# A change to a kernel

A Trainium2 kernel in Tile. Each change is traced through the code before it is run; then its result is given, and at the end why.

## The inputs

From the reference program:

~~~python
D_MODEL = 1024
BATCH = 1
SEQ = 1024
DEPTH = 1
DEC_BATCH = 1
DEC_SEQ = 32
PAST_LEN = 512
CHUNK = 64
H_A = 4
DK_A = 128
DV_A = 256
GATE_RANK = 16
GATE_TAU = 16.0
H_B = 8
HD_B = 64
BAND_CHUNKS = 8
REL_CLIP = 128
D_FF = 2816
CONV_W = 3
PLE_DIM = 256
EPS = 1e-6
QK_A = H_A * DK_A
V_A = H_A * DV_A
W_B = H_B * HD_B
REACH = BAND_CHUNKS * CHUNK
IN_SIZES = (QK_A, QK_A, V_A, V_A, GATE_RANK, W_B, W_B, W_B, D_MODEL, D_MODEL)
N_IN = sum(IN_SIZES)
kernel_name = 'hybrid_gla_chunkband_stream_step'
_drawn_inputs = setup_inputs
def setup_inputs(seed: int = 0) -> dict:
    key = jax.random.key(seed)
    ks = iter(jax.random.split(key, 32))
    nrm = lambda shape, scale: scale * jax.random.normal(next(ks), shape, jnp.float32)
    gain = lambda shape: 1.0 + nrm(shape, 0.01)
    lc = min(REACH, PAST_LEN)
    return {
        'x_prompt': nrm((BATCH, SEQ, D_MODEL), 1.0),
        'x_sample': nrm((DEC_BATCH, DEC_SEQ, D_MODEL), 1.0),
        'cache_attn_k': nrm((DEPTH, DEC_BATCH, lc, H_B, HD_B), 1.0),
        'cache_attn_v': nrm((DEPTH, DEC_BATCH, lc, H_B, HD_B), 1.0),
        'state_gla': nrm((DEPTH, DEC_BATCH, H_A, DK_A, DV_A), 1.0),
        'state_conv': nrm((DEPTH, DEC_BATCH, CONV_W - 1, D_FF), 1.0),
        'p_prompt': nrm((DEPTH, BATCH, SEQ, PLE_DIM), 1.0),
        'p_sample': nrm((DEPTH, DEC_BATCH, DEC_SEQ, PLE_DIM), 1.0),
        'g_pre_mix': gain((DEPTH, D_MODEL)),
        'w_in': nrm((DEPTH, D_MODEL, N_IN), D_MODEL ** -0.5),
        'w_a2': nrm((DEPTH, GATE_RANK, QK_A), GATE_RANK ** -0.5),
        'b_a2': nrm((DEPTH, QK_A), 0.1),
        'g_gla': gain((DEPTH, V_A)),
        'rel_bias': nrm((DEPTH, H_B, 2 * REL_CLIP + 1), 0.1),
        'w_br_a': nrm((DEPTH, V_A, D_MODEL), V_A ** -0.5),
        'w_br_b': nrm((DEPTH, W_B, D_MODEL), W_B ** -0.5),
        'w_out': nrm((DEPTH, D_MODEL, D_MODEL), D_MODEL ** -0.5),
        'g_post_mix': gain((DEPTH, D_MODEL)),
        'g_pre_ffn': gain((DEPTH, D_MODEL)),
        'w_up': nrm((DEPTH, D_MODEL, 2 * D_FF), D_MODEL ** -0.5),
        'conv_w': nrm((DEPTH, CONV_W, D_FF), CONV_W ** -0.5),
        'conv_b': nrm((DEPTH, D_FF), 0.02),
        'w_down': nrm((DEPTH, D_FF, D_MODEL), D_FF ** -0.5),
        'g_post_ffn': gain((DEPTH, D_MODEL)),
        'g_pre_ple': gain((DEPTH, D_MODEL)),
        'w_ple_gate': nrm((DEPTH, D_MODEL, D_MODEL), D_MODEL ** -0.5),
        'w_ple': nrm((DEPTH, PLE_DIM, D_MODEL), PLE_DIM ** -0.5),
        'g_post_ple': gain((DEPTH, D_MODEL)),
    }
def setup_inputs(seed=0):
    import zlib
    import numpy as np
    out = dict(_drawn_inputs(seed))
    spreads = {}
    factors = {'g_pre_mix': 3.649,
     'g_gla': 36.903,
     'rel_bias': 19.592,
     'g_post_mix': 35.787,
     'g_pre_ffn': 32.343,
     'conv_b': 21.021,
     'g_post_ffn': 196.482,
     'g_pre_ple': 193.336,
     'g_post_ple': 200.0,
     'cache_attn_k': 8.0,
     'cache_attn_v': 8.0,
     'state_conv': 4.205}
    for name, (base, spread) in spreads.items():
        noise = np.random.default_rng([zlib.crc32(name.encode()), seed]).standard_normal(out[name].shape)
        drawn = base * np.exp(spread * noise) if base else spread * noise
        out[name] = __import__('jax').numpy.asarray(drawn.astype(out[name].dtype))
    for name, factor in factors.items():
        out[name] = (out[name] * factor).astype(out[name].dtype)
    return out
~~~

## The kernel

This version passes the check below.

~~~python
import numpy as np
import concourse.bass as bass
import concourse.bacc as bacc
import concourse.tile as tile
from concourse import mybir
from concourse.bass_utils import run_bass_kernel_spmd
from concourse.masks import make_identity
F32 = mybir.dt.float32
F32R = mybir.dt.float32r
U8 = mybir.dt.uint8
AF = mybir.ActivationFunctionType
ALU = mybir.AluOpType
P = 128
D = 1024
KT = 8
NP = 1024
NS = 32
T = NP + NS
CW = 352
NC = 3
DFF = 2816
FT = 22
EPS = 1e-6
TAU = 16.0
NEG = -3.0e38
G_PRE_MIX, G_GLA, G_POST_MIX, G_PRE_FFN, G_POST_FFN, G_PRE_PLE, G_POST_PLE = range(0, 56, 8)
B_A2, CONV_W, CONV_B = 56, 60, 126
N_VEC = 148
Q0, K0, V0, R0, QB0, KB0, VB0, GA0, GB0 = 0, 4, 8, 16, 24, 28, 32, 36, 44
BAND_GATES = (0, 1, 1, 3)
GLA_GATES = (3, 3, 3, 2)
def emit(tc, a):
    nc = tc.nc
    ve, ac, po, pe, dma = nc.vector, nc.scalar, nc.gpsimd, nc.tensor, nc.sync
    uid = [0]
    def nm(s):
        uid[0] += 1
        return f"{s}_{uid[0]}"
    def pool(name, bufs=1, side="left"):
        return tc.alloc_tile_pool(name=name, bufs=bufs, side=side, reuse_waits="tile")
    def tl(p, shape, dt=F32, tag=None, bufs=None):
        tag = tag or nm("t")
        kw = {} if bufs is None else {"bufs": bufs}
        return p.tile(list(shape), dt, name=nm(tag), tag=tag, **kw)
    psum = tc.alloc_tile_pool(name="psum", bufs=1, space=bass.MemoryType.PSUM)
    dram = tc.alloc_tile_pool(name="dram", bufs=1, space=bass.MemoryType.DRAM)
    def ps_mm():
        return tl(psum, [P, 512], tag="mm", bufs=2)
    def ps_two():
        return tl(psum, [P, 2, 512], tag="two", bufs=2)
    def ps_one():
        return tl(psum, [P, 512], tag="one", bufs=2)
    cst = pool("cst")
    wp = pool("wp")
    ev = pool("ev")
    def evt():
        return tl(ev, [P, T], tag="ev", bufs=4)
    vec = tl(cst, [P, N_VEC], tag="vec")
    dma.dma_start(vec, a["vec"])
    onesM = tl(cst, [P, P], tag="onesM")
    po.memset(onesM, 1.0 / D)
    onesH = tl(cst, [P, P], tag="onesH")
    po.memset(onesH, 1.0 / 256)
    ident = tl(cst, [P, P], tag="ident")
    make_identity(nc, ident)
    rstds = [tl(cst, [P, CW], tag=f"rstd{c}") for c in range(NC)]
    def rstd(s, rows=P):
        c = s.start // CW
        return rstds[c][:rows, s.start - c * CW : s.stop - c * CW]
    convst = tl(cst, [P, FT, 2], tag="convst")
    dma.dma_start(convst, a["state_conv"])
    convo = tl(cst, [P, FT, 4], tag="convo")
    def col(i):
        return vec[:, i : i + 1]
    def weights(src, eng=po):
        raw = tl(wp, [P, KT, P], tag="raw", bufs=2)
        dma.dma_start(raw, src)
        hi = tl(wp, [P, KT, P], F32R, tag="whi", bufs=2)
        lo = tl(wp, [P, KT, P], F32R, tag="wlo", bufs=2)
        with tc.high_priority():
            ac.activation(hi, raw, AF.Copy)
            eng.tensor_tensor(lo, raw, hi, op=ALU.subtract)
        return hi, lo
    def product(ps, hi, lo, blocks, xh, xl, first=True, last=True):
        n = len(blocks)
        for i, (b, kt) in enumerate(blocks):
            pe.matmul(ps, hi[:, b], xh(kt), start=(first and i == 0), stop=False)
            pe.matmul(ps, hi[:, b], xl(kt), start=False, stop=False)
            pe.matmul(ps, lo[:, b], xh(kt), start=False, stop=(last and i == n - 1))
    def split_hi_lo(hi, lo, src):
        ac.activation(hi, src, AF.Copy)
        ve.tensor_tensor(lo, src, hi, op=ALU.subtract)
    def log_exp():
        tc.keep_in_program_order(ac.preload_act_table_set("natural_log_exp_and_others"))
    def inv_rms(out, acc, ones, tmp):
        n = acc.shape[-1]
        ps = ps_one()[:, :n]
        pe.matmul(ps, ones, acc, start=True, stop=True)
        y0 = tl(tmp, [P, CW], tag="y0", bufs=2)[:, :n]
        t = tl(tmp, [P, CW], tag="y1", bufs=2)[:, :n]
        ac.activation(y0, ps, AF.Ln)
        ac.activation(y0, y0, AF.Exp, scale=-0.5)
        ve.tensor_tensor(t, y0, y0, op=ALU.mult)
        ve.scalar_tensor_tensor(t, t, -0.5, ps, op0=ALU.mult, op1=ALU.mult)
        ve.scalar_tensor_tensor(out, t, 1.5, y0, op0=ALU.add, op1=ALU.mult)
    def sum_squares(acc, i, src, eps_term, tmp, add=ve):
        n = src.shape[-1]
        if i == 0:
            ac.activation(acc, src, AF.Square)
            return
        sq = tl(tmp, [P, CW], tag="sq", bufs=3)[:, :n]
        ac.activation(sq, src, AF.Square)
        if i == 1:
            ve.scalar_tensor_tensor(acc, sq, eps_term, acc, op0=ALU.add, op1=ALU.add)
        else:
            add.tensor_tensor(acc, acc, sq, op=ALU.add)
    d_pl = tl(dram, [8, P, T], tag="d_pl")
    xp = pool("xp", side="right")
    pp = pool("pp", side="right")
    ph = tl(pp, [P, 2, T], F32R, tag="ph")
    pl = tl(pp, [P, 2, T], F32R, tag="pl")
    pin = [tl(pp, [P, T], tag="pin", bufs=2) for kt in range(2)]
    wple = [weights(a["w_ple"][0])]
    for kt in range(2):
        dma.dma_start(pin[kt], a["p"][kt])
        split_hi_lo(ph[:, kt], pl[:, kt], pin[kt])
    st = pool("st", side="right")
    xin = [tl(st, [P, T], tag="xin", bufs=4) for kt in range(KT)]
    for kt in range(4):
        dma.dma_start(xin[kt], a["x"][kt])
    wple.append(weights(a["w_ple"][1]))
    for kt in range(4, KT):
        dma.dma_start(xin[kt], a["x"][kt])
    for n in range(KT):
        hi, lo = wple[n // 4]
        z = tl(pp, [P, T], tag="zple", bufs=2)
        for c in range(NC):
            s = slice(c * CW, (c + 1) * CW)
            ps = ps_mm()[:, :CW]
            product(ps, hi, lo, [(2 * (n % 4) + k, k) for k in range(2)], lambda k: ph[:, k, s], lambda k: pl[:, k, s])
            ac.activation(z[:, s], ps, AF.Copy)
        dma.dma_start(d_pl[n], z)
    xh = tl(xp, [P, KT, T], F32R, tag="xh")
    xl = tl(xp, [P, KT, T], F32R, tag="xl")
    accx = tl(st, [P, T], tag="accx")
    for kt in range(KT):
        x = xin[kt]
        ac.activation(xh[:, kt], x, AF.Copy, scale=col(G_PRE_MIX + kt))
        ve.scalar_tensor_tensor(xl[:, kt], x, col(G_PRE_MIX + kt), xh[:, kt], op0=ALU.mult, op1=ALU.subtract)
        q = accx if kt == 0 else x
        if kt % 2:
            po.tensor_tensor(q, x, x, op=ALU.mult)
        else:
            ac.activation(q, x, AF.Square)
        if kt == 1:
            ve.scalar_tensor_tensor(accx, x, 8 * EPS, accx, op0=ALU.add, op1=ALU.add)
        elif kt > 1:
            ve.tensor_tensor(accx, accx, x, op=ALU.add)
    log_exp()
    for c in range(NC):
        s = slice(c * CW, (c + 1) * CW)
        inv_rms(rstd(s), accx[:, s], onesM, st)
    st.release()
    pp.release()
    def project(n, evac):
        hi, lo = weights(a["w_in"][n])
        for c in range(NC):
            s = slice(c * CW, (c + 1) * CW)
            ps = ps_mm()[:, :CW]
            product(ps, hi, lo, [(k, k) for k in range(KT)], lambda k: xh[:, k, s], lambda k: xl[:, k, s])
            with tc.high_priority():
                evac(ps, s)
    def to_tile(t):
        return lambda ps, s: ve.tensor_tensor(t[:, s], ps, rstd(s), op=ALU.mult)
    d_ob = tl(dram, [4, P, T], tag="d_ob")
    bp = pool("bp")
    def band_project(hp):
        kf = tl(bp, [P, NP + 512 + NS], tag="kf")
        dma.dma_start(kf[:, NP : NP + 512], a["cache_k"][hp])
        def evac_k(ps, s):
            if s.stop <= NP:
                ve.tensor_tensor(kf[:, s], ps, rstd(s), op=ALU.mult)
            else:
                n = NP - s.start
                ve.tensor_tensor(kf[:, s.start : NP], ps[:, :n], rstd(slice(s.start, NP)), op=ALU.mult)
                ve.tensor_tensor(kf[:, NP + 512 :], ps[:, n:], rstd(slice(NP, T)), op=ALU.mult)
        qf, vf = evt(), evt()
        project(QB0 + hp, lambda ps, s: ve.scalar_tensor_tensor(qf[:, s], ps, 0.125, rstd(s), op0=ALU.mult, op1=ALU.mult))
        project(KB0 + hp, evac_k)
        project(VB0 + hp, to_tile(vf))
        dma.dma_start(a["o_kp"][hp], kf[:, 512:NP])
        dma.dma_start(a["o_ks"][hp], kf[:, NP + 512 :])
        dma.dma_start(a["o_vp"][hp], vf[:, 512:NP])
        dma.dma_start(a["o_vs"][hp], vf[:, NP:])
        vs = tl(bp, [P, 13, 2 * P], F32R, tag="vs")
        def split_v(j, n, src, rows):
            d = vs[:rows, j : j + n]
            ac.activation(d[:, :, 0:64], src[:, :, 0:64], AF.Copy)
            ac.activation(d[:, :, 192:256], src[:, :, 64:128], AF.Copy)
            ve.tensor_tensor(d[:, :, 64:128], src[:, :, 0:64], d[:, :, 0:64], op=ALU.subtract)
            ve.tensor_tensor(d[:, :, 128:192], src[:, :, 64:128], d[:, :, 192:256], op=ALU.subtract)
        for g in range(2):
            ps = ps_one()
            for j in range(4):
                pe.transpose(ps[:, j * P : (j + 1) * P], vf[:, (4 * g + j) * P : (4 * g + j + 1) * P], ident)
            split_v(4 * g, 4, ps.rearrange("p (j f) -> p j f", f=P), P)
        ps = ps_one()
        pe.transpose(ps[:NS, :P], vf[:, NP:], ident)
        split_v(12, 1, ps[:NS, :P].rearrange("p (j f) -> p j f", f=P), NS)
        cv = tl(bp, [P, 4, P], tag="cv")
        dma.dma_start(cv, a["cache_v"][hp])
        split_v(8, 4, cv, P)
        return qf, kf, vs
    def band_head(hp, hd, qf, kf, vs, ob):
        r = slice(64 * hd, 64 * hd + 64)
        o = slice(64 - 64 * hd, 128 - 64 * hd)
        qs = tl(bp, [P, T], F32R, tag="qs", bufs=2)
        ac.activation(qs[r], qf[r], AF.Copy)
        ve.tensor_tensor(qs[o], qf[r], qs[r], op=ALU.subtract)
        kh = tl(bp, [P, NP + 512 + NS], F32R, tag="kh", bufs=2)
        kl = tl(bp, [P, NP + 512 + NS], F32R, tag="kl", bufs=2)
        ac.activation(kh[r], kf[r], AF.Copy)
        ac.activation(kh[o], kf[r], AF.Copy)
        ve.tensor_tensor(kl[r], kf[r], kh[r], op=ALU.subtract)
        ve.tensor_copy(kl[o], kl[r])
        bias = tl(bp, [P, 640], tag="bias", bufs=2)
        dma.dma_start(bias, a["rel"][2 * hp + hd])
        po.memset(bias[64:128, 0:64], NEG)
        po.memset(bias[0:64, 576:640], NEG)
        def probs(q0, nq, k0, w, b0):
            ps = ps_two()
            h = 1 if w <= 512 else 2
            wh = w // h
            sc = ps[:nq, :h, :wh]
            for i in range(h):
                ks = slice(k0 + i * wh, k0 + (i + 1) * wh)
                pe.matmul(ps[:nq, i, :wh], qs[:, q0 : q0 + nq], kh[:, ks], start=True, stop=False)
                pe.matmul(ps[:nq, i, :wh], qs[:, q0 : q0 + nq], kl[:, ks], start=False, stop=True)
            s = tl(bp, [P, 640], tag="s", bufs=2)[:nq, :w]
            sv = s.rearrange("p (h w) -> p h w", h=h)
            bv = bias[:nq, b0 : b0 + w].rearrange("p (h w) -> p h w", h=h)
            sm = tl(bp, [P, 4], tag="sm", bufs=4)
            ve.tensor_tensor_reduce(sv, sc, bv, scale=-1.0, scalar=-NEG, op0=ALU.add, op1=ALU.min, accum_out=sm[:nq, 0:1])
            ac.activation(s, s, AF.Exp, scale=-1.0, bias=sm[:nq, 0:1], accum_out=sm[:nq, 1:2])
            ve.reciprocal(sm[:nq, 2:3], sm[:nq, 1:2])
            ve.tensor_scalar(s, s, sm[:nq, 2:3], None, op0=ALU.mult)
            return s
        def transposed(s, nq, w, ph, pl):
            nb = (w + P - 1) // P
            tp = ps_two()
            tv = tp.rearrange("p a (b q) -> p (a b) q", q=P)
            for b in range(nb):
                n = min(P, w - b * P)
                pe.transpose(tv[:n, b, :nq], s[:, b * P : b * P + n], ident[:nq, :nq])
            full = w // P
            ac.activation(ph[:, :full], tv[:, :full, :nq], AF.Copy)
            ve.tensor_tensor(pl[:, :full], tv[:, :full, :nq], ph[:, :full], op=ALU.subtract)
            if w % P:
                n = w % P
                ac.activation(ph[:n, full], tv[:n, full, :nq], AF.Copy)
                ve.tensor_tensor(pl[:n, full], tv[:n, full, :nq], ph[:n, full], op=ALU.subtract)
        def gather(ps, n, out):
            t = tl(bp, [P, 256], tag="ot", bufs=2)[r, :n]
            ac.activation(t, ps[o, :n], AF.Copy)
            ve.tensor_tensor(out, ps[r, :n], t, op=ALU.add)
        vd = slice(hd * P, hd * P + P)
        def pair(t):
            kb = max(0, 2 * t - 4)
            use = [range(max(0, 2 * t + j - 4), 2 * t + j + 1) for j in range(2)]
            got = {}
            def first(j):
                ka = use[j][0]
                w = len(use[j]) * P
                got[j] = probs((2 * t + j) * P, P, ka * P, w, 640 - w)
            def second(j):
                if j == 0:
                    got["h"] = tl(bp, [P, 6, 2, P], F32R, tag="pt", bufs=3)
                    got["l"] = tl(bp, [P, 6, 2, P], F32R, tag="pt", bufs=3)
                ks = slice(use[j][0] - kb, use[j][-1] + 1 - kb)
                transposed(got[j], P, len(use[j]) * P, got["h"][:, ks, j], got["l"][:, ks, j])
            def third():
                ps = ps_one()
                both = [k for k in use[0] if k in use[1]]
                work = [(k, 0, 2) for k in both]
                work += [(k, j, j + 1) for j in range(2) for k in use[j] if k not in both]
                for i, (k, j0, j1) in enumerate(work):
                    for x in "hl":
                        pe.matmul(ps[:, j0 * P : j1 * P], vs[:, k, vd], got[x][:, k - kb, j0:j1],
                                  start=(i == 0 and x == "h"), stop=(i == len(work) - 1 and x == "l"))
                gather(ps, 256, ob[r, 256 * t : 256 * t + 256])
            return [(lambda: first(0), lambda: second(0), None), (lambda: first(1), lambda: second(1), third)]
        def sample():
            got = {}
            def first():
                got["s"] = probs(NP, NS, NP, 512 + NS, 0)
            def second():
                got["h"] = tl(bp, [P, 6, 2, P], F32R, tag="pt", bufs=3)
                got["l"] = tl(bp, [P, 6, 2, P], F32R, tag="pt", bufs=3)
                transposed(got["s"], NS, 512 + NS, got["h"][:, :, 0, :NS], got["l"][:, :, 0, :NS])
            def third():
                ps = ps_one()
                for k in range(5):
                    n = P if k < 4 else NS
                    for x in "hl":
                        pe.matmul(ps[:, :NS], vs[:n, 8 + k, vd], got[x][:n, k, 0, :NS],
                                  start=(k == 0 and x == "h"), stop=(k == 4 and x == "l"))
                gather(ps, NS, ob[r, NP:])
            return [(first, second, third)]
        return [w for t in range(4) for w in pair(t)] + sample()
    d_ga = tl(dram, [8, P, T], tag="d_ga")
    d_gb = tl(dram, [8, P, T], tag="d_gb")
    todo_gates = [(n, w, d) for n in range(8) for w, d in ((GA0, d_ga), (GB0, d_gb))]
    def gates(cnt):
        for n, w0, dst in todo_gates[:cnt]:
            g = evt()
            project(w0 + n, to_tile(g))
            ac.activation(g, g, AF.Sigmoid)
            dma.dma_start(dst[n], g)
        del todo_gates[:cnt]
    for hp in range(4):
        qf, kf, vs = band_project(hp)
        ob = evt()
        work = band_head(hp, 0, qf, kf, vs, ob) + band_head(hp, 1, qf, kf, vs, ob)
        for i in range(len(work) + 2):
            if i < len(work):
                work[i][0]()
            if 1 <= i <= len(work):
                work[i - 1][1]()
            if i >= 2 and work[i - 2][2]:
                work[i - 2][2]()
        dma.dma_start(d_ob[hp], ob)
        gates(BAND_GATES[hp])
    bp.release()
    d_oa = tl(dram, [8, P, T], tag="d_oa")
    d_sr = tl(dram, [8, P, T], tag="d_sr")
    gp = pool("gp")
    alr = tl(gp, [16, T], tag="alr")
    wa2 = tl(gp, [16, 512], tag="wa2")
    dma.dma_start(wa2, a["w_a2"])
    war = tl(gp, [P, KT, 16], tag="war")
    dma.dma_start(war, a["w_alr"])
    was = tl(gp, [P, KT, 48], F32R, tag="was")
    zero = tl(gp, [P, KT, 16], tag="zero")
    po.memset(zero, 0.0)
    ve.tensor_copy(was[:, :, 16:32], zero)
    ve.tensor_copy(was[:, :, 0:16], war)
    ve.tensor_tensor(was[:, :, 32:48], war, was[:, :, 0:16], op=ALU.subtract)
    for c in range(NC):
        s = slice(c * CW, (c + 1) * CW)
        ps = ps_mm()[:48, :CW]
        for kt in range(KT):
            pe.matmul(ps, was[:, kt], xh[:, kt, s], start=(kt == 0), stop=False)
            pe.matmul(ps, was[:, kt], xl[:, kt, s], start=False, stop=(kt == KT - 1))
        ac.activation(alr[:, s], ps[32:48], AF.Copy)
        ve.tensor_tensor(alr[:, s], ps[0:16], alr[:, s], op=ALU.add)
        ve.tensor_tensor(alr[:, s], alr[:, s], rstd(s, 16), op=ALU.mult)
    masks = tl(gp, [P, 7, 64], U8, tag="masks")
    mf = tl(gp, [P, 64], tag="mf", bufs=2)
    for l in range(7):
        m = 1 << l
        mf = tl(gp, [P, 64], tag="mf", bufs=2)
        po.memset(mf, 1.0)
        v = mf.rearrange("p (n m) -> p n m", m=m)
        pat = [[-2 * m, 64 // m], [0, m]]
        po.affine_select(out=v, in_=v, pattern=pat, compare_op=ALU.is_ge, fill=0.0, base=0, channel_multiplier=1)
        pat = [[2 * m, 64 // m], [0, m]]
        po.affine_select(out=v, in_=v, pattern=pat, compare_op=ALU.is_ge, fill=0.0, base=m - 1, channel_multiplier=-1)
        ve.tensor_copy(masks[:, l], mf)
    eye = tl(gp, [P, P], U8, tag="eye")
    ve.tensor_copy(eye, ident)
    scores = []
    for i in range(2):
        scores.append(tl(gp, [P, P], tag=f"scores{i}"))
        po.memset(scores[i], 0.0)
    scores_s = tl(gp, [NS, NS], tag="scores_s")
    po.memset(scores_s, 0.0)
    SEGS = [(0, 256), (256, 256), (512, 256), (768, 288)]
    def blocks(t, m):
        return t.rearrange("p (n s) -> p n s", s=2 * m)
    def gla_project(h):
        q = tl(gp, [P, T], tag="q")
        k = tl(gp, [P, T], tag="k")
        vt = tl(gp, [P, 9, 256], tag="vt")
        project(Q0 + h, lambda ps, s: ve.scalar_tensor_tensor(q[:, s], ps, float(P ** -0.5), rstd(s), op0=ALU.mult, op1=ALU.mult))
        project(K0 + h, to_tile(k))
        vf = []
        for j in range(2):
            vf.append(evt())
            project(V0 + 2 * h + j, to_tile(vf[j]))
        for n in range(0, 9, 2):
            cnt = min(2, 9 - n)
            ps = ps_one()
            w = P if n < 8 else NS
            for i in range(cnt):
                for j in range(2):
                    pe.transpose(ps[:w, i * 256 + j * P : i * 256 + (j + 1) * P], vf[j][:, (n + i) * P : (n + i) * P + w], ident)
            ac.activation(vt[:w, n : n + cnt], ps[:w, : cnt * 256].rearrange("p (i v) -> p i v", v=256), AF.Copy)
        return q, k, vt
    def gla_rest(h):
        for j in range(2):
            r = evt()
            project(R0 + 2 * h + j, to_tile(r))
            ac.activation(r, r, AF.Silu)
            dma.dma_start(d_sr[2 * h + j], r)
    def gla_head(h, q, k, vt):
        b = tl(gp, [P, T], tag="b")
        ua, ub = tl(gp, [P, T], tag="ua"), tl(gp, [P, T], tag="ub")
        for c in range(NC):
            s = slice(c * CW, (c + 1) * CW)
            ps = ps_one()[:, :CW]
            pe.matmul(ps, wa2[:, h * P : (h + 1) * P], alr[:, s], start=True, stop=True)
            ac.activation(ua[:, s], ps, AF.Abs, bias=col(B_A2 + h))
            ve.tensor_scalar(ub[:, s], ps, col(B_A2 + h), 0.0, op0=ALU.add, op1=ALU.min)
        ac.activation(ua, ua, AF.Exp, scale=-1.0)
        ac.activation(ua, ua, AF.Ln, bias=1.0)
        for n in range(9):
            s = slice(n * P, min(T, n * P + P))
            ve.tensor_tensor_scan(b[:, s], ub[:, s], ua[:, s], 0.0, op0=ALU.add, op1=ALU.subtract)
        bl = tl(gp, [P, 9], tag="bl", bufs=2)
        ac.activation(bl[:, 0:8], b[:, 0:NP].rearrange("p (n s) -> p n s", s=P)[:, :, P - 1], AF.Exp, scale=1.0 / TAU)
        ac.activation(bl[:, 8:9], b[:, T - 1 : T], AF.Exp, scale=1.0 / TAU)
        bo, qo = blocks(b, 1), tl(gp, [P, T // 2], tag="qo")
        ve.tensor_tensor(qo, bo[:, :, 1], bo[:, :, 0], op=ALU.subtract)
        ac.activation(qo, qo, AF.Exp, scale=1.0 / TAU)
        ve.tensor_tensor(qo, qo, blocks(q, 1)[:, :, 1], op=ALU.mult)
        state = None
        for t0, nt in SEGS:
            x = tl(gp, [P, 8, 288], tag="x", bufs=2)
            for l in range(1, 7):
                m = 1 << l
                w = nt if 2 * m <= NS else 256
                d = tl(gp, [P, 288], tag="d", bufs=3)[:, :w]
                bv, dv, xv = blocks(b[:, t0 : t0 + w], m), blocks(d, m), blocks(x[:, l - 1, :w], m)
                ve.tensor_tensor(dv, bv, bv[:, :, m - 1 : m].to_broadcast([P, w // (2 * m), 2 * m]), op=ALU.subtract)
                ac.activation(dv[:, :, 0:m], dv[:, :, 0:m], AF.Exp, scale=-1.0 / TAU)
                ac.activation(dv[:, :, m:], dv[:, :, m:], AF.Exp, scale=1.0 / TAU)
                ve.tensor_tensor(xv[:, :, 0:m], dv[:, :, 0:m], blocks(k[:, t0 : t0 + w], m)[:, :, 0:m], op=ALU.mult)
                ve.tensor_tensor(xv[:, :, m:], dv[:, :, m:], blocks(q[:, t0 : t0 + w], m)[:, :, m:], op=ALU.mult)
            xk, xq = x[:, 6], x[:, 7]
            bv = b[:, t0 : t0 + 256].rearrange("p (n s) -> p n s", s=P)
            ve.tensor_tensor(xk[:, :256].rearrange("p (n s) -> p n s", s=P), bv[:, :, P - 1 : P].to_broadcast([P, 2, P]), bv, op=ALU.subtract)
            if nt > 256:
                ve.tensor_tensor(xk[:, 256:nt], b[:, T - 1 : T].to_broadcast([P, NS]), b[:, NP:T], op=ALU.subtract)
            ac.activation(xk[:, :nt], xk[:, :nt], AF.Exp, scale=1.0 / TAU)
            ve.tensor_tensor(xk[:, :nt], xk[:, :nt], k[:, t0 : t0 + nt], op=ALU.mult)
            ac.activation(xq[:, :nt], b[:, t0 : t0 + nt], AF.Exp, scale=1.0 / TAU)
            ve.tensor_tensor(xq[:, :nt], xq[:, :nt], q[:, t0 : t0 + nt], op=ALU.mult)
            ot = tl(gp, [P, 2, 288], tag="ot", bufs=2)
            for n in range(t0 // P, (t0 + nt + P - 1) // P):
                w = P if n < 8 else NS
                o0 = n * P - t0
                cs = slice(o0, o0 + w)
                top = 7 if n < 8 else 5
                sp = ps_two()
                for l in range(1, top):
                    m = 1 << l
                    pe.matmul(sp[:w, 0, 64 * (l - 1) : 64 * (l - 1) + w // 2], x[:, l - 1, cs], blocks(x[:, l - 1, cs], m)[:, :, m:], start=True, stop=True)
                pe.matmul(sp[:w, 1, 0:w], k[:, n * P : n * P + w], q[:, n * P : n * P + w], start=True, stop=True)
                pe.matmul(sp[:w, 1, P : P + w // 2], k[:, n * P : n * P + w], qo[:, n * 64 : n * 64 + w // 2], start=True, stop=True)
                sc = scores[n % 2] if n < 8 else scores_s
                ve.copy_predicated(sc, eye[:w, :w], sp[:w, 1, 0:w])
                for l in range(top):
                    m = 1 << l
                    src = sp[:w, 0, 64 * (l - 1) : 64 * (l - 1) + w // 2] if l else sp[:w, 1, P : P + w // 2]
                    ve.copy_predicated(blocks(sc, m)[:, :, m:], masks[:w, l, : w // 2].rearrange("p (n m) -> p n m", m=m), src.rearrange("p (n m) -> p n m", m=m))
                if n == 8:
                    state = tl(gp, [P, 256], tag="state", bufs=3)
                    dma.dma_start(state, a["state_gla"][h])
                ps = ps_one()
                for j in range(2):
                    f = slice(j * P, (j + 1) * P)
                    pe.matmul(ps[:, j * P : j * P + w], vt[:w, n, f], sc, start=True, stop=(n == 0))
                    if n:
                        pe.matmul(ps[:, j * P : j * P + w], state[:, f], xq[:, cs], start=False, stop=True)
                ac.activation(ot[:, :, cs], ps[:, :256].rearrange("p (j t) -> p j t", t=P)[:, :, :w], AF.Copy)
                kp = ps_one()
                pe.transpose(kp[:w, :P], xk[:, cs], ident)
                kt = tl(gp, [P, P], tag="kt", bufs=2)
                ac.activation(kt[:w], kp[:w, :P], AF.Copy)
                up = ps_one()[:, :256]
                pe.matmul(up, kt[:w], vt[:w, n], start=True, stop=True)
                new = tl(gp, [P, 256], tag="state", bufs=3)
                if n == 0:
                    ve.tensor_copy(new, up)
                else:
                    ve.scalar_tensor_tensor(new, state, bl[:, n : n + 1], up, op0=ALU.mult, op1=ALU.add)
                state = new
                if n == 7:
                    dma.dma_start(a["o_gp"][h], state)
                if n == 8:
                    dma.dma_start(a["o_gs"][h], state)
            sr = tl(gp, [P, 2, 288], tag="sr", bufs=2)
            dma.dma_start(sr[:, :, :nt], d_sr[2 * h : 2 * h + 2, :, t0 : t0 + nt].rearrange("j p t -> p j t"))
            sq = tl(gp, [P, 2, 288], tag="sq2")
            ac.activation(sq[:, :, :nt], ot[:, :, :nt], AF.Square)
            acc = tl(gp, [P, 288], tag="acc2")[:, :nt]
            ve.scalar_tensor_tensor(acc, sq[:, 0, :nt], 2 * EPS, sq[:, 1, :nt], op0=ALU.add, op1=ALU.add)
            rs = tl(gp, [P, 288], tag="rs2")[:, :nt]
            inv_rms(rs, acc, onesH, gp)
            for j in range(2):
                o = ot[:, j, :nt]
                ve.scalar_tensor_tensor(o, o, col(G_GLA + 2 * h + j), rs, op0=ALU.mult, op1=ALU.mult)
                ve.tensor_tensor(o, o, sr[:, j, :nt], op=ALU.mult)
            dma.dma_start(d_oa[2 * h : 2 * h + 2, :, t0 : t0 + nt].rearrange("j p t -> p j t"), ot[:, :, :nt])
    for h in range(4):
        q, k, vt = gla_project(h)
        gla_rest(h)
        gla_head(h, q, k, vt)
        gates(GLA_GATES[h])
    xp.release()
    bo = pool("bo", side="right")
    bh = tl(bo, [P, 4, T], F32R, tag="bh")
    bl = tl(bo, [P, 4, T], F32R, tag="bl")
    for kt in range(4):
        t = evt()
        dma.dma_start(t, d_ob[kt])
        split_hi_lo(bh[:, kt], bl[:, kt], t)
    d_tb = tl(dram, [8, P, T], tag="d_tb")
    for n2 in range(4):
        hi, lo = weights(a["w_br_b"][n2])
        for i in range(2):
            n = 2 * n2 + i
            g = evt()
            dma.dma_start(g, d_gb[n])
            for c in range(NC):
                s = slice(c * CW, (c + 1) * CW)
                ps = ps_mm()[:, :CW]
                product(ps, hi, lo, [(4 * i + k, k) for k in range(4)], lambda k: bh[:, k, s], lambda k: bl[:, k, s])
                ve.tensor_tensor(g[:, s], ps, g[:, s], op=ALU.mult)
            dma.dma_start(d_tb[n], g)
    bo.release()
    gp.release()
    op = pool("op")
    oh = tl(op, [P, KT, T], F32R, tag="oh")
    ol = tl(op, [P, KT, T], F32R, tag="ol")
    for kt in range(KT):
        t = evt()
        dma.dma_start(t, d_oa[kt])
        split_hi_lo(oh[:, kt], ol[:, kt], t)
    mp = pool("mp", side="right")
    mh = tl(mp, [P, KT, T], F32R, tag="mh")
    ml = tl(mp, [P, KT, T], F32R, tag="ml")
    for n in range(KT):
        hi, lo = weights(a["w_br_a"][n])
        g, t = evt(), evt()
        dma.dma_start(g, d_ga[n])
        dma.dma_start(t, d_tb[n])
        for c in range(NC):
            s = slice(c * CW, (c + 1) * CW)
            ps = ps_mm()[:, :CW]
            product(ps, hi, lo, [(k, k) for k in range(KT)], lambda k: oh[:, k, s], lambda k: ol[:, k, s])
            ve.tensor_tensor(g[:, s], ps, g[:, s], op=ALU.mult)
            ve.tensor_tensor(g[:, s], g[:, s], t[:, s], op=ALU.add)
            split_hi_lo(mh[:, n, s], ml[:, n, s], g[:, s])
    op.release()
    ev.release()
    def chunk(c):
        return slice(c * CW, (c + 1) * CW)
    def post_norm(c, z, acc, g, resid, keep, g_next, nh, nl, tmp):
        s = chunk(c)
        log_exp()
        rs = tl(tmp, [P, CW], tag="rs", bufs=2)
        inv_rms(rs, acc, onesM, tmp)
        acc2 = tl(tmp, [P, CW], tag="accn", bufs=2)
        for kt in range(KT):
            r = tl(tmp, [P, CW], tag="res", bufs=3)
            dma.dma_start(r, resid[kt, :, s])
            zz = z[:, kt]
            ve.scalar_tensor_tensor(zz, zz, col(g + kt), rs, op0=ALU.mult, op1=ALU.mult)
            ve.tensor_tensor(zz, zz, r, op=ALU.add)
            dma.dma_start(keep[kt, :, s], zz)
            if g_next is None:
                continue
            ac.activation(nh[:, kt, s], zz, AF.Copy, scale=col(g_next + kt))
            ve.scalar_tensor_tensor(nl[:, kt, s], zz, col(g_next + kt), nh[:, kt, s], op0=ALU.mult, op1=ALU.subtract)
            sum_squares(acc2, kt, zz, 8 * EPS, tmp, po)
        if g_next is not None:
            inv_rms(rstd(s), acc2, onesM, tmp)
    d_x1 = tl(dram, [8, P, T], tag="d_x1")
    d_x2 = tl(dram, [8, P, T], tag="d_x2")
    hp_ = pool("hp")
    hh = tl(hp_, [P, KT, T], F32R, tag="hh")
    hl = tl(hp_, [P, KT, T], F32R, tag="hl")
    zp = pool("zp")
    for cs in ((0,), (1,), (2,)):
        zs = {c: tl(zp, [P, KT, CW], tag="z", bufs=2) for c in cs}
        accs = {c: tl(zp, [P, CW], tag="accz", bufs=2) for c in cs}
        for n in range(KT):
            hi, lo = weights(a["w_out"][n], (po, ve)[n % 2])
            for c in cs:
                s = chunk(c)
                ps = ps_mm()[:, :CW]
                product(ps, hi, lo, [(k, k) for k in range(KT)], lambda k: mh[:, k, s], lambda k: ml[:, k, s])
                ac.activation(zs[c][:, n], ps, AF.Copy)
                sum_squares(accs[c], n, zs[c][:, n], 8 * EPS, zp)
        for c in cs:
            post_norm(c, zs[c], accs[c], G_POST_MIX, a["x"], d_x1, G_PRE_FFN, hh, hl, zp)
    zp.release()
    mp.release()
    yp = pool("yp")
    y = tl(yp, [P, KT, T], tag="y")
    up = pool("up", side="right")
    fp = pool("fp", side="right")
    GW = 2 + NP + 2 + NS
    def up_tile(f):
        gx = tl(fp, [P, GW], tag="gx", bufs=2)
        av = tl(fp, [P, T], tag="av", bufs=2)
        po.memset(gx[:, 0:2], 0.0)
        po.tensor_copy(gx[:, NP + 2 : NP + 4], convst[:, f])
        def evac_g(ps, s):
            if s.stop <= NP:
                ve.tensor_tensor(gx[:, s.start + 2 : s.stop + 2], ps, rstd(s), op=ALU.mult)
            else:
                n = NP - s.start
                ve.tensor_tensor(gx[:, s.start + 2 : NP + 2], ps[:, :n], rstd(slice(s.start, NP)), op=ALU.mult)
                ve.tensor_tensor(gx[:, NP + 4 :], ps[:, n:], rstd(slice(NP, T)), op=ALU.mult)
        w = [weights(a["w_up"][FT + f]), weights(a["w_up"][f])]
        order = [(0, 0), (0, 1), (0, 2), (1, 0), (1, 1), (1, 2)]
        if f == 0:
            order = [(0, 0), (0, 1), (1, 0), (1, 1), (0, 2), (1, 2)]
        for j, c in order:
            s = chunk(c)
            ps = ps_mm()[:, :CW]
            product(ps, w[j][0], w[j][1], [(k, k) for k in range(KT)], lambda k: hh[:, k, s], lambda k: hl[:, k, s])
            if j == 0:
                evac_g(ps, s)
            else:
                ve.tensor_tensor(av[:, s], ps, rstd(s), op=ALU.mult)
        gc = tl(fp, [P, GW - 2], tag="gc", bufs=1)
        L = GW - 2
        cw = [col(CONV_W + 3 * f + i) for i in range(3)]
        ac.activation(gc, gx[:, 0:L], AF.Identity, scale=cw[0], bias=col(CONV_B + f))
        ve.scalar_tensor_tensor(gc, gx[:, 1 : L + 1], cw[1], gc, op0=ALU.mult, op1=ALU.add)
        ve.scalar_tensor_tensor(gc, gx[:, 2 : L + 2], cw[2], gc, op0=ALU.mult, op1=ALU.add)
        po.tensor_copy(convo[:, f, 0:2], gx[:, NP : NP + 2])
        po.tensor_copy(convo[:, f, 2:4], gx[:, GW - 2 : GW])
        ac.activation(gc, gc, AF.Gelu_apprx_tanh)
        ve.tensor_tensor(av[:, 0:NP], gc[:, 0:NP], av[:, 0:NP], op=ALU.mult)
        ve.tensor_tensor(av[:, NP:T], gc[:, NP + 2 :], av[:, NP:T], op=ALU.mult)
        uh = tl(up, [P, T], F32R, tag="uh", bufs=5)
        ul = tl(up, [P, T], F32R, tag="ul", bufs=5)
        split_hi_lo(uh, ul, av)
        return uh, ul
    groups = [range(0, 2)] + [range(i, i + 4) for i in range(2, FT, 4)]
    todo = [f for g in groups for f in g]
    u = {}
    def down(gi, cs, post):
        g = groups[gi]
        nk = len(g)
        per = 2
        for n2 in range(KT // per):
            hi, lo = weights(a["w_down"][gi * 4 + n2])
            for i in range(per):
                n = per * n2 + i
                for c in cs:
                    s = chunk(c)
                    ps = ps_mm()[:, :CW]
                    product(ps, hi, lo, [(4 * i + 4 - nk + k, k) for k in range(nk)], lambda k: u[g[k]][0][:, s], lambda k: u[g[k]][1][:, s])
                    if gi == 0:
                        ac.activation(y[:, n, s], ps, AF.Copy)
                    else:
                        ve.tensor_tensor(y[:, n, s], y[:, n, s], ps, op=ALU.add)
                    if post is not None:
                        sum_squares(post[c], n, y[:, n, s], 8 * EPS, np_)
    u[0] = up_tile(0)
    for gi, g in enumerate(groups):
        for f in g[1:]:
            u[f] = up_tile(f)
        if gi + 1 < len(groups):
            u[groups[gi + 1][0]] = up_tile(groups[gi + 1][0])
            down(gi, (0, 1, 2), None)
    dma.dma_start(a["o_conv"], convo)
    fp.release()
    eh, el = hh, hl
    np_ = pool("np")
    accs = {c: tl(np_, [P, CW], tag=f"accy{c}") for c in range(NC)}
    for cs in ((0,), (1,), (2,)):
        down(len(groups) - 1, cs, accs)
        for c in cs:
            post_norm(c, y[:, :, chunk(c)], accs[c], G_POST_FFN, d_x1, d_x2, G_PRE_PLE, eh, el, np_)
    up.release()
    pp = pool("pp", side="right")
    for cs in ((0,), (1,), (2,)):
        accs = {c: tl(pp, [P, CW], tag="accp", bufs=2) for c in cs}
        for n in range(KT):
            hi, lo = weights(a["w_ple_gate"][n], (po, ve)[n % 2])
            for c in cs:
                s = chunk(c)
                ps = ps_mm()[:, :CW]
                product(ps, hi, lo, [(k, k) for k in range(KT)], lambda k: eh[:, k, s], lambda k: el[:, k, s])
                g = tl(pp, [P, CW], tag="gate", bufs=3)
                t = tl(pp, [P, CW], tag="plt", bufs=3)
                dma.dma_start(t, d_pl[n, :, s])
                ve.tensor_tensor(g, ps, rstd(s), op=ALU.mult)
                ac.activation(g, g, AF.Sigmoid)
                ve.tensor_tensor(y[:, n, s], t, g, op=ALU.mult)
                sum_squares(accs[c], n, y[:, n, s], 8 * EPS, pp)
        for c in cs:
            post_norm(c, y[:, :, chunk(c)], accs[c], G_POST_PLE, d_x2, a["y"], None, None, None, pp)
    pp.release()
    np_.release()
    yp.release()
    hp_.release()
    wp.release()
    cst.release()
    dram.release()
    psum.release()
def _slabs(w, cols):
    k = w.shape[0]
    out = np.stack([w[:, c : c + P].reshape(k // P, P, P).transpose(1, 0, 2) for c in cols])
    return np.ascontiguousarray(out)
def _packed(s, per):
    n, p, k, c = s.shape
    return np.ascontiguousarray(s.reshape(n // per, per, p, k, c).transpose(0, 2, 1, 3, 4).reshape(n // per, p, per * k, c))
def _tiles(v):
    return v.reshape(-1, P).T
def kernel(**inputs):
    i = {k: np.asarray(v) for k, v in inputs.items()}
    f = np.float32
    arr = {}
    x = np.concatenate([i["x_prompt"][0], i["x_sample"][0]], axis=0)
    arr["x"] = np.ascontiguousarray(x.T).reshape(KT, P, T)
    p = np.concatenate([i["p_prompt"][0, 0], i["p_sample"][0, 0]], axis=0)
    arr["p"] = np.ascontiguousarray(p.T).reshape(2, P, T)
    w_in = i["w_in"][0]
    cols = list(range(0, 3072, P)) + list(range(3088, 3088 + 3 * 512, P)) + list(range(4624, 6672, P))
    arr["w_in"] = _slabs(w_in, cols)
    arr["w_alr"] = np.ascontiguousarray(w_in[:, 3072:3088].reshape(KT, P, 16).transpose(1, 0, 2))
    arr["w_a2"] = np.ascontiguousarray(i["w_a2"][0])
    tiles8 = list(range(0, D, P))
    arr["w_br_a"] = _slabs(i["w_br_a"][0], tiles8)
    arr["w_br_b"] = _packed(_slabs(i["w_br_b"][0], tiles8), 2)
    arr["w_out"] = _slabs(i["w_out"][0], tiles8)
    arr["w_ple_gate"] = _slabs(i["w_ple_gate"][0], tiles8)
    arr["w_ple"] = _packed(_slabs(i["w_ple"][0], tiles8), 4)
    arr["w_up"] = _slabs(i["w_up"][0], list(range(0, 2 * DFF, P)))
    wd = np.concatenate([np.zeros((2 * P, D), f), i["w_down"][0]], axis=0)
    arr["w_down"] = np.concatenate([_packed(_slabs(wd[g * 512 : (g + 1) * 512], tiles8), 2) for g in range(6)], axis=0)
    conv_w = i["conv_w"][0].reshape(3, FT, P).transpose(2, 1, 0).reshape(P, 3 * FT)
    arr["vec"] = np.ascontiguousarray(np.concatenate(
        [_tiles(i[n][0]) for n in ("g_pre_mix", "g_gla", "g_post_mix", "g_pre_ffn", "g_post_ffn", "g_pre_ple", "g_post_ple")]
        + [_tiles(i["b_a2"][0]), conv_w, _tiles(i["conv_b"][0])], axis=1))
    arr["state_gla"] = np.ascontiguousarray(i["state_gla"][0, 0])
    arr["state_conv"] = np.ascontiguousarray(i["state_conv"][0, 0].reshape(2, FT, P).transpose(2, 1, 0))
    arr["cache_k"] = np.ascontiguousarray(i["cache_attn_k"][0, 0].reshape(512, 4, P).transpose(1, 2, 0))
    arr["cache_v"] = np.ascontiguousarray(i["cache_attn_v"][0, 0].reshape(4, P, 4, P).transpose(2, 1, 0, 3))
    at = np.clip(512 + np.arange(P)[:, None] - np.arange(640)[None, :], -128, 128) + 128
    arr["rel"] = np.ascontiguousarray(i["rel_bias"][0][:, at])
    outs = {
        "y": (KT, P, T), "o_kp": (4, P, 512), "o_vp": (4, P, 512), "o_ks": (4, P, NS), "o_vs": (4, P, NS),
        "o_gp": (4, P, 256), "o_gs": (4, P, 256), "o_conv": (P, FT, 4),
    }
    nc = bacc.Bacc("TRN2", target_bir_lowering=False, num_devices=1)
    a, feed = {}, {}
    for n, v in arr.items():
        feed[f"in_{n}"] = v
        a[n] = nc.dram_tensor(f"in_{n}", v.shape, mybir.dt.from_np(v.dtype), kind="ExternalInput").ap()
    for n, s in outs.items():
        a[n] = nc.dram_tensor(f"out_{n}", s, F32, kind="ExternalOutput").ap()
    with tile.TileContext(nc, schedule_with_timeline_sim=True) as tc:
        emit(tc, a)
    r = run_bass_kernel_spmd(nc, [feed], core_ids=[0]).results[0]
    o = {n: np.asarray(r[f"out_{n}"]) for n in outs}
    y = o["y"].reshape(D, T).T
    def rows(v):
        n = v.shape[-1]
        return np.ascontiguousarray(v.reshape(8, 64, n).transpose(2, 0, 1))[None, None]
    conv = o["o_conv"].transpose(2, 1, 0).reshape(4, DFF)
    return (
        np.ascontiguousarray(y[:NP])[None], np.ascontiguousarray(y[NP:])[None],
        rows(o["o_kp"]), rows(o["o_vp"]),
        o["o_gp"][None, None], np.ascontiguousarray(conv[0:2])[None, None],
        rows(o["o_ks"]), rows(o["o_vs"]),
        o["o_gs"][None, None], np.ascontiguousarray(conv[2:4])[None, None],
    )
~~~

## The check

Each version is built for the chip and then run in the instruction-level simulator with its race detector on. The run must end, and the outputs must be finite and agree with the reference within bounds. A version can fail by a data race, a semaphore race, a deadlock, NaN or inf, wrong values, a read of memory that it has not written, or a refusal by the build. The simulator fills memory that was never written with NaN and refuses most reads of bytes that still belong to an earlier tile. Tile gives a tile its slot at its first write; tiles of one tag take their slots in the order in which the code first writes them, while other ready work may be reordered; a deadlock over slots is found when the kernel is built.

## Change 1, to the kernel above

~~~diff
--- before.py
+++ after.py
@@ -236,7 +236,7 @@
                 ks = slice(k0 + i * wh, k0 + (i + 1) * wh)
                 pe.matmul(ps[:nq, i, :wh], qs[:, q0 : q0 + nq], kh[:, ks], start=True, stop=False)
                 pe.matmul(ps[:nq, i, :wh], qs[:, q0 : q0 + nq], kl[:, ks], start=False, stop=True)
-            s = tl(bp, [P, 640], tag="s", bufs=2)[:nq, :w]
+            s = tl(bp, [P, 640], tag="s", bufs=3)[:nq, :w]
             sv = s.rearrange("p (h w) -> p h w", h=h)
             bv = bias[:nq, b0 : b0 + w].rearrange("p (h w) -> p h w", h=h)
             sm = tl(bp, [P, 4], tag="sm", bufs=4)
@@ -245,20 +245,13 @@
             ve.reciprocal(sm[:nq, 2:3], sm[:nq, 1:2])
             ve.tensor_scalar(s, s, sm[:nq, 2:3], None, op0=ALU.mult)
             return s
-        def transposed(s, nq, w, ph, pl):
-            nb = (w + P - 1) // P
-            tp = ps_two()
-            tv = tp.rearrange("p a (b q) -> p (a b) q", q=P)
-            for b in range(nb):
-                n = min(P, w - b * P)
-                pe.transpose(tv[:n, b, :nq], s[:, b * P : b * P + n], ident[:nq, :nq])
-            full = w // P
-            ac.activation(ph[:, :full], tv[:, :full, :nq], AF.Copy)
-            ve.tensor_tensor(pl[:, :full], tv[:, :full, :nq], ph[:, :full], op=ALU.subtract)
-            if w % P:
-                n = w % P
-                ac.activation(ph[:n, full], tv[:n, full, :nq], AF.Copy)
-                ve.tensor_tensor(pl[:n, full], tv[:n, full, :nq], ph[:n, full], op=ALU.subtract)
+        def transposed(parts, nq, out):
+            tp = ps_one()
+            for i, (s, k0, n) in enumerate(parts):
+                pe.transpose(tp[:n, i * nq : (i + 1) * nq], s[:, k0 : k0 + n], ident[:nq, :nq])
+            tv = tp[: parts[0][2], : len(parts) * nq].rearrange("p (b q) -> p b q", q=nq)
+            ac.activation(out[0], tv, AF.Copy)
+            ve.tensor_tensor(out[1], tv, out[0], op=ALU.subtract)
         def gather(ps, n, out):
             t = tl(bp, [P, 256], tag="ot", bufs=2)[r, :n]
             ac.activation(t, ps[o, :n], AF.Copy)
@@ -276,8 +269,12 @@
                 if j == 0:
                     got["h"] = tl(bp, [P, 6, 2, P], F32R, tag="pt", bufs=3)
                     got["l"] = tl(bp, [P, 6, 2, P], F32R, tag="pt", bufs=3)
-                ks = slice(use[j][0] - kb, use[j][-1] + 1 - kb)
-                transposed(got[j], P, len(use[j]) * P, got["h"][:, ks, j], got["l"][:, ks, j])
+                n = min(4, len(use[j]))
+                k0 = use[j][0] - kb
+                transposed([(got[j], b * P, P) for b in range(n)], P, [got[x][:, k0 : k0 + n, j] for x in "hl"])
+                if j == 1 and len(use[1]) == 5:
+                    both = [got[x].rearrange("p k j q -> p (k j) q")[:, 8:12:3] for x in "hl"]
+                    transposed([(got[0], 4 * P, P), (got[1], 4 * P, P)], P, both)
             def third():
                 ps = ps_one()
                 both = [k for k in use[0] if k in use[1]]
@@ -296,7 +293,8 @@
             def second():
                 got["h"] = tl(bp, [P, 6, 2, P], F32R, tag="pt", bufs=3)
                 got["l"] = tl(bp, [P, 6, 2, P], F32R, tag="pt", bufs=3)
-                transposed(got["s"], NS, 512 + NS, got["h"][:, :, 0, :NS], got["l"][:, :, 0, :NS])
+                transposed([(got["s"], b * P, P) for b in range(4)], NS, [got[x][:, :4, 0, :NS] for x in "hl"])
+                transposed([(got["s"], 4 * P, NS)], NS, [got[x][:NS, 4:5, 0, :NS] for x in "hl"])
             def third():
                 ps = ps_one()
                 for k in range(5):
~~~

### Trace

1. Hunks in order.
- `probs`: tag `s` goes from `bufs=2` to `bufs=3` in `bp`.
- `transposed`: takes `(parts, nq, out)`. It draws PSUM tag `one` instead of `two`, makes one PE transpose per part, then one ACT copy into `out[0]` and one DVE subtract into `out[1]`.
- `second` in `pair`: transposes at most four blocks. For `j == 1` with five blocks, a second call moves block 4 of both `got[0]` and `got[1]` into `(k j)` indices `8:12:3`.
- `second` in `sample`: two calls, four full blocks and then the 32-row block.

2. Does the third `s` buffer fit? Bytes per partition in the band phase:
- `cst`: 592 + 3·512 + 3·1408 + 176 + 352 = 6880.
- `wp`: 6·4096 = 24576. `ev`: 4·4224 = 16896. `xp`: 2·8·4224 = 67584.
- `bp`: kf 6272, vs 13312, cv 2048, qs 8448, kh and kl 25088, bias 5120, s 7680, sm 64, pt 18432, ot 2048, in all 88512.

The sum is 204448 B. The Trainium skill's SBUF page gives about 208 KiB usable, 212992 B, which leaves about 8 KiB. Space holds.

3. Are the block indices right?
- t=0: `use[0]` is {0} and `use[1]` is {0,1}, so n is 1 and 2 and there is no extra call.
- t=1: lengths are 3 and 4, again no extra call.
- t=2: kb=0, `use[0]` is 0..4 and `use[1]` is 1..5. For j=0, k0=0 and columns 0..3 are filled, leaving column 4 for j=0, which is flat index 4·2+0=8. For j=1, k0=1 and columns 1..4 are filled, leaving column 5 for j=1, flat index 11.
- `8:12:3` names exactly 8 and 11, and the parts order (`got[0]`, then `got[1]`) matches.
- t=3 has kb=2 and the same offsets.

Every column that `third` reads is therefore written, and the indices close on `[:, 8:12:3]`.

4. Is `got[0]` still in its slot when `second(1)` reads it? For t=2 the work items are 4 and 5. Trip i=6 runs `first` of item 6 (a third `s` tile) and then `second` of item 5, which reads the tiles of items 4 and 5. Three slots hold all three. Item 7's tile is first written at i=7, after those reads are in the code. This is what `bufs=3` buys, and there is no cycle on `s`.

5. Shapes and legality. Four blocks at nq=128 fill 512 fp32, one bank. In the sample case, four parts at nq=32 use 128 columns, and the last part has n=32 with `tp[:32, 0:32]`. `tv` takes `parts[0][2]` rows, and all parts of one call share that n. The DVE subtract has one PSUM input, `tv`, and one SBUF input, which the PSUM page allows. The outputs `[:NS, 4:5, 0, :NS]` are [32,1,32], matching `tv`. These operands are legal.

6. Now the slots of tag `one`. `transposed` used to draw from `two`; it now shares `ps_one` (`bufs=2`) with `third`. Tag `pt` has `bufs=3`, and each item group takes two tiles, h and l. The loop runs `work[i][0]()`, then `work[i - 1][1]()`, then `work[i - 2][2]()`, so `second` of the next group precedes `third` of the previous one. Can these two tags wait on each other?

Ordinary trip, i=3:
- `second(2)` belongs to pair t=1, j=0. Pair 0 holds two `pt` slots, h0 and l0, until `third` of item 1.
- The transpose writes tp2, in one `one` slot. The ACT copy first-writes h1, taking the last `pt` slot.
- The DVE subtract first-writes l1, which needs h0 or l0 released. Both are read by the matmuls of item 1's `third`, which come later in the same trip.
- tp2 stays held, because its reader, the subtract, is waiting. `third(1)` needs one `one` slot. The other slot held item 1's transposes, whose h0 and l0 targets already have slots, so it frees.
- The matmuls run, h0 and l0 release, l1 is written, tp2 releases. No cycle here, since only one `one` tile is pinned.

7. Middle trip, i=6: `second(5)` makes two `transposed` calls, but for j=1. Its h and l were first written at i=5, so neither call waits on a `pt` slot. `work[4][2]` is None in this trip. Both `one` tiles drain. At i=7, `second(6)` makes one call with j=0, as in step 6, followed by `third(5)`. This also moves.

8. Trip i=9: `first(9)` is head 1's first item, then `second(8)` is the sample item of head 0, then `third(7)` of pair t=3.
- `pt`: pair 3 holds two of three slots (h3, l3) until the matmuls of `third(7)` have read them.
- First call: the transposes write tpA, taking one `one` slot. ACT writes `got["h"]` of the sample, taking the third `pt` slot. DVE `ve.tensor_tensor(out[1], ...)` first-writes `got["l"]` and needs h3 or l3 released.
- Second call: the transpose writes tpB, taking the other `one` slot. ACT copies it into h. Its DVE subtract writes the same `got["l"]` tile, whose slot is still missing, so tpB is pinned as well.
- `third(7)`: `ps = ps_one()` is the next `one` tile, first written by its first matmul. It needs tpA or tpB released.

The chain is: ps waits for tpA or tpB; each waits for its subtract into `got["l"]`; that write waits for h3 or l3; those wait for the matmuls of `third(7)`, which write ps.

9. Can reordering escape? `third(7)` would have to take a `one` slot before tpB. Tiles of one tag are first written in the code's order, and tpA and tpB both precede ps, so it cannot. Could a `pt` slot come from elsewhere? Pair 2's tiles are already gone, and only h3, l3 and the sample's h exist. Does another reader of h3 or l3 matter? After `second(7)`, only `third(7)` reads them. In the earlier code the sample's transposes drew from `two`, so ps could still find a `one` slot. The cycle closes on every schedule.

10. Weighing. Indices, lifetimes of `s`, space and operand legality hold. The slot cycle between `one` and `pt` at the sample item of the first head (hp=0) is certain and is met while slots are allocated, so it should surface when the kernel is built. No value or race fault was found ahead of it. The forecast is a deadlock over slots.

Verdict before the run: it deadlocks (chance of passing: 4 in 100).

### Result

The version deadlocked.

~~~text
DeadlockException: Deadlock detected!
Tile cv_414_2377 (needed by I-2378, InstDMACopy from kernel.py::211) is waiting for a slot of tag 'cv' of pool 'bp' (bufs=1); all of that tag's slots are held by cv_254_1494.
Tile kf_389_2091 (needed by I-2092, InstDMACopy from kernel.py::179) is waiting for a slot of tag 'kf' of pool 'bp' (bufs=1); all of that tag's slots are held by kf_229_1208.
Tile vs_250_1469 (needed by I-1496, InstActivation from kernel.py::198) is waiting for a slot of tag 'vs' of pool 'bp' (bufs=1); all of that tag's slots are held by vs_97_673.
Tile bias_263_1523 (needed by I-1524, InstDMACopy from kernel.py::227) is waiting for a slot of tag 'bias' of pool 'bp' (bufs=2); all of that tag's slots are held by bias_110_727, bias_259_1510.
Tile one_169_948 (needed by I-949, InstMatmult from kernel.py::285) is waiting for a slot of tag 'one' of pool 'psum' (bufs=2); all of that tag's slots are held by one_167_937, one_168_944.
Tile pt_166_936 (needed by I-943, InstTensorTensor from kernel.py::254) is waiting for a slot of tag 'pt' of pool 'bp' (bufs=3); all of that tag's slots are held by pt_152_878, pt_153_879, pt_165_935.
Tile s_184_1010 (needed by I-1012, InstCustomDveAnt from kernel.py::243) is waiting for a slot of tag 's' of pool 'bp' (bufs=3); all of that tag's slots are held by s_163_929, s_172_967, s_180_996.
Tile two_195_1050 (needed by I-1051, InstMatmult from kernel.py::237) is waiting for a slot of tag 'two' of pool 'psum' (bufs=2); all of that tag's slots are held by two_183_1007, two_191_1032.
Tile qs_260_1514 (needed by I-1515, InstActivation from kernel.py::218) is waiting for a slot of tag 'qs' of pool 'bp' (bufs=2); all of that tag's slots are held by qs_107_718, qs_256_1501.
Tile kh_261_1517 (needed by I-1519, InstActivation from kernel.py::222) is waiting for a slot of tag 'kh' of pool 'bp' (bufs=2); all of that tag's slots are held by kh_108_721, kh_257_1504.
[cut]
~~~

## Trying a fix

Step 8 found this cycle. `one_169_948` waits on `one_167_937` and `one_168_944`, tpA and tpB; `pt_166_936`, the sample's l, waits on `pt_152_878`, `pt_153_879` and `pt_165_935`: h3, l3 and the sample's h. The sample must stop needing a fourth `pt` slot; its h and l each use only half a tile.

~~~diff
--- before.py
+++ after.py
@@ -292,8 +292,8 @@
                 got["s"] = probs(NP, NS, NP, 512 + NS, 0)
             def second():
-                got["h"] = tl(bp, [P, 6, 2, P], F32R, tag="pt", bufs=3)
-                got["l"] = tl(bp, [P, 6, 2, P], F32R, tag="pt", bufs=3)
-                transposed([(got["s"], b * P, P) for b in range(4)], NS, [got[x][:, :4, 0, :NS] for x in "hl"])
-                transposed([(got["s"], 4 * P, NS)], NS, [got[x][:NS, 4:5, 0, :NS] for x in "hl"])
+                pt = tl(bp, [P, 6, 2, P], F32R, tag="pt", bufs=3)
+                got["h"], got["l"] = pt[:, :, 0], pt[:, :, 1]
+                transposed([(got["s"], b * P, P) for b in range(4)], NS, [got[x][:, :4, :NS] for x in "hl"])
+                transposed([(got["s"], 4 * P, NS)], NS, [got[x][:NS, 4:5, :NS] for x in "hl"])
             def third():
                 ps = ps_one()
@@ -301,5 +301,5 @@
                     n = P if k < 4 else NS
                     for x in "hl":
-                        pe.matmul(ps[:, :NS], vs[:n, 8 + k, vd], got[x][:n, k, 0, :NS],
+                        pe.matmul(ps[:, :NS], vs[:n, 8 + k, vd], got[x][:n, k, :NS],
                                   start=(k == 0 and x == "h"), stop=(k == 4 and x == "l"))
                 gather(ps, NS, ob[r, NP:])
~~~

At i=9 the sample takes only the third `pt` slot, so both subtracts run while h3 and l3 are live, tpA and tpB drain, and `third(7)` gets its `one` slot. Head 1 repeats this at i=18. Pair starts pin one `one` tile at most. No bytes are added, and the halves are disjoint. The remaining risk is a value or build fault that the deadlock hid; tracing already passed the `8:12:3` slice. Chance of passing: 88 in 100.

The patched version passed the check.

The pass confirms that the sample with one `pt` tile closes no cycle; the patched version was not run on a chip. It cures the fault and keeps the change; h and l now share one slot and are released together. "must stop needing a fourth `pt` slot" is too strong: drawing one `one` tile for both sample calls would leave a slot for `third(7)`. "only half a tile" overstates: each uses 5·32 of 1536 columns.

## Why change 1 failed

The deciding rule, that tiles of one tag are first written in code order, is Tile's as the check states it, and it keeps `third` from taking a `one` slot ahead of the sample's transposes. Before the change `transposed` drew from `two`, so a subtract waiting for a `pt` slot pinned a tile of that tag and left `one` free for `third`.

On a chip. The build stops while the instructions are being ordered, so no program exists and nothing reaches a chip.

The trace in hindsight. Step 8 decided it, and steps 6 and 7 rightly set the ordinary trip and the double call at i=6 apart from it. The result agrees with step 9: the scheduler found no escape. That none exists rests on the code-order rule, not on this one build. Step 3's indices are consistent with the patched version, which keeps the pair's lines; of step 5's operands, the sample's outputs are now views of one tile with the same shapes.

To carry over. When a change moves work to a tag that a later stage of a software pipeline also draws from, count the tiles of that tag which can be pinned by a write waiting for a slot of another tag that only the later stage frees, and do so at the odd item, such as the sample's two calls, as well as the ordinary trip.
